# A change to a kernel

A Trainium2 kernel in raw Bass. Each change is traced through the code before it is run; then its result is given, and at the end why.

## The inputs

From the reference program:

~~~python
D_MODEL = 1024
BATCH = 1
SEQ = 256
DEPTH = 2
HEAD_DIM = 64
DIL_PAIRS = ((128, 1), (512, 4), (2048, 16))
N_DIL_GROUPS = len(DIL_PAIRS)
DIL_HEADS_PER_GROUP = 4
DIL_HEADS = N_DIL_GROUPS * DIL_HEADS_PER_GROUP
SB_HEADS = 4
DIL_WIDTH = DIL_HEADS * HEAD_DIM
SB_WIDTH = SB_HEADS * HEAD_DIM
DIL_OUT_WIDTH = DIL_HEADS_PER_GROUP * HEAD_DIM
N_BRANCHES = 2
IN_COLS = 3 * DIL_WIDTH + 3 * SB_WIDTH + N_BRANCHES * D_MODEL
D_FF = 2816
CONV_WIDTH = 3
ROPE_THETA = 500000.0
ROPE_DIM = HEAD_DIM // 4
Q_BLOCK = 128
NORM_EPS = 1e-5
MAX_POS_OFFSET = 4096
MASK_VALUE = -1e30
CHUNK = 64
N_MEM = 256
EPS = 1e-6
NEG_INF = -1e30
H_A = 8
DH_A = 64
D_LAT = 128
H_IDX = 8
DH_IDX = 64
TOPK_MAX = 256
H_B = 4
DH_B = 64
H_C = 16
H_C_KV = 2
G_C = H_C // H_C_KV
DH_C = 64
WINDOW = 128
WIN_CHUNKS = WINDOW // CHUNK
BAND = (WIN_CHUNKS + 1) * CHUNK
H_X = 4
DH_X = 64
D_FF_2 = 4 * D_MODEL
N_BUCKETS = 32
MAX_DIST = 1024
H_BIAS = H_A + H_B + H_C
N_EVEN = (DEPTH + 1) // 2
N_ODD = DEPTH // 2
def setup_inputs(seed=0):
    out = dict(first_inputs(seed))
    for name, value in second_inputs(seed + 1).items():
        if name != "x":
            out[name + "_2"] = value
    return out
def setup_inputs(seed=0):
    import zlib
    import numpy as np
    out = dict(_drawn_inputs(seed))
    spreads = {}
    factors = {'od_sinks_2': 8.0}
    for name, (base, spread) in spreads.items():
        noise = np.random.default_rng([zlib.crc32(name.encode()), seed]).standard_normal(out[name].shape)
        drawn = base * np.exp(spread * noise) if base else spread * noise
        out[name] = __import__('jax').numpy.asarray(drawn.astype(out[name].dtype))
    for name, factor in factors.items():
        out[name] = (out[name] * factor).astype(out[name].dtype)
    return out
~~~

## The kernel

This version passes the check below. Parts that the changes do not touch are left out, as marked.

~~~python
from contextlib import ExitStack
import concourse.bass as bass
import numpy as np
from concourse import mybir
F32 = mybir.dt.float32
F32R = mybir.dt.float32r
BF16 = mybir.dt.bfloat16
I32 = mybir.dt.int32
ALU = mybir.AluOpType
ACT = mybir.ActivationFunctionType
AX = mybir.AxisListType
P = 128
TT = 2
SEQ = TT * P
D = 1024
KD = D // P
DEPTH = 2
# ... lines 18 to 23 left out
NGC = 2 * D // GC
GATE_HALVES = 4 * NGC
# ... lines 26 to 98 left out
    for qt in range(TT):
# ... lines 100 to 129 left out
def build_network(nc, a, out):
# ... lines 131 to 200 left out
        for tt in range(TT):
            plan.group(("ox", l, tt), "dve")
        plan.job(("wo", l), tall(a["xa_wo_2"][l], 0, 2))
        for tt in range(TT):
# ... lines 205 to 233 left out
    with ExitStack() as ctx:
# ... lines 235 to 245 left out
        mhi = sb("mhi", [P, KD, SEQ], F32R)
        mlo = sb("mlo", [P, KD, SEQ], F32R)
# ... lines 248 to 265 left out
        low = sb("low", [P, TT, 16])
        ps = ctx.enter_context(nc.psum_tensor("ps", [P, 8, 512], F32))
# ... lines 268 to 331 left out
        pe_grp = sem("pe_grp")
        grp_act = sem("grp_act")
        first_block_hi = sem("first_block_hi")
        grp_dve = sem("grp_dve")
# ... lines 336 to 353 left out
        wo_out = sem("wo_out")
        at_s = sem("at_s")
        at_t = sem("at_t")
        at_e = sem("at_e")
# ... lines 358 to 422 left out
        def yb(tt, c):
            return 2 * tt + c % 2
        def in2_banks(l, p):
            late = (((4, (6, 2)), (5, (7, 3))), ((1, (1, 3)), (2, (6, 2))))[l % 2]
            return dict(late).get(p, (yb(0, p), yb(1, p)))
        def yxb(tt, c):
            return ((2, 3), (0, 1))[tt][c]
        def y2b(tt, c):
            return 6 * c + tt
        def unit(qt, slot, w, parts, bias, pv, o_bank, o_col, sel_mask=None):
            return dict(qt=qt, slot=slot, w=w, parts=parts, bias=bias, pv=pv, o_bank=o_bank, o_col=o_col, sel=sel_mask)
        def half(i):
            return 64 * (i % 2)
# ... lines 436 to 449 left out
        def head_unit(qt, q, k, nk_of, bias, v, slot, o, masked):
            nk = nk_of(qt)
            return unit(qt, slot, nk, [(0, nk, q(qt), k(nk))], bias(qt, nk), [v(s) for s in range(nk // P)], *o(qt),
# ... lines 453 to 498 left out
        for l in range(DEPTH):
# ... lines 500 to 505 left out
            stages.append((("cross", l), [head_unit(qt, *h) for qt in range(TT) for h in cross_heads()]))
        first_unit, n_units = {}, 0
        units_of = {}
        for k, us in stages:
            for d in us:
                d["wide"] = us[-1]["w"] > SEQ
# ... lines 512 to 517 stand in the diff
        n_copies = {"dve": 0, "act": 0}
        for k, us in stages:
            for i, d in enumerate(us):
                if d["wide"]:
                    eng = ("dve", "act")[i % 2] if i < len(us) - 1 else "dve"
# ... lines 523 to 529 stand in the diff
        low_by_pool = sorted([2 * plan.jobs["w1", l, 1][0] + h for l in range(DEPTH) for h in range(2)] +
                             [2 * plan.jobs["wo", l][0] + 1 for l in range(DEPTH)] + [2 * plan.jobs["w1", l, 0][0] for l in range(DEPTH)])
        def wait_lo(eng, m):
            if m in low_by_pool:
                eng.wait_ge(lo_pool, low_by_pool.index(m) + 1)
            else:
                eng.wait_ge(lo_done, m + 1 - sum(k < m for k in low_by_pool))
        def wait_copied(eng, u):
            by, n = copied_by[u]
            eng.wait_ge(at_yd if by == "dve" else at_ya, n)
        x_after, total = {}, 0
        for key in [k for l in range(DEPTH) for k in (("mix", l), ("ffn", l))] + [("final", 0)] + \
# ... lines 542 to 548 left out
        def wait_product(eng, key, tt, c=1):
            if c == 0 and key in by_columns:
                eng.wait_ge(cols_out, TT * by_columns.index(key) + tt + 1)
            else:
                eng.wait_ge(pe_out, 4 * plan.jobs[key][-1] + 3 + tt)
        def wait_cross_out(eng, l, tt, c):
            if tt == c == 1:
                eng.wait_ge(pe_out, 4 * plan.jobs["wo", l][0] + 4)
            else:
                eng.wait_ge(wo_out, 3 * l + 2 * tt + c + 1)
# ... lines 559 to 564 left out
        def wait_turned(eng, n, f=1):
            eng.wait_ge(pe_out, 4 * n + 3 + f)
# ... lines 567 to 576 left out
        def evs_act2(l, what, j=0):
# ... lines 578 to 581 left out
            place = IN2_ORDER[l % 2].index(j) if what == "in2" else 0
# ... lines 583 to 598 left out
        def sbl(h):
            return mlo[:].rearrange("p b n -> p (b n)")[:, 384 * h:384 * (h + 1)]
# ... lines 601 to 605 left out
            at = first + (768 * (u % 2) if d["wide"] else SEQ * (u % 4))
            return work[:, at:at + d["w"]]
        def scores_of(u, d):
# ... lines 609 to 620 stand in the diff
            at = d["w"] * (u % 2)
            return ps[:, 4 + u // 2 % 2, at:at + d["w"]]
        def pair_width(d):
# ... lines 624 to 635 left out
        def bank_of(key):
            if key[0] == "qk2" and key[2] in (2, 3):
                return 2
# ... lines 639 to 645 stand in the diff
                return (2, 0)[key[2]]
            if key[0] == "o2" and key[1] % 2 == 0 and key[2] >= 2:
                return (6, 2)[key[2] - 2]
            if key[0] == "xm":
                return ((4, 5, 2, 3), (2, 3, 0, 1))[key[2]][key[3]]
            if key[0] == "xx":
                return (4, 5, 0, 1)[key[2]]
            return 4 + plan.groups[key] % 2
        def odd_heads_at(g):
            return o_nat[:, g // 2, 512 * (g % 2):512 * (g % 2) + 512]
        def odd_spread(g):
# ... lines 657 to 672 left out
        def group_ready(eng, key):
            eng.wait_ge(pe_grp, plan.groups[key] + 1)
# ... lines 675 to 719 left out
        def _(pool):
# ... lines 721 to 755 left out
            for l in range(DEPTH):
# ... lines 757 to 770 left out
                if l == DEPTH - 1:
                    pool.wait_ge(pe_grp, plan.groups["mix", l, 3] + 1)
# ... lines 773 to 800 left out
            for l in range(DEPTH):
# ... lines 802 to 818 left out
                else:
# ... lines 820 to 828 left out
                    for g in range(2):
                        blk = slice(2 * g, 2 * g + 2)
                        pool.wait_ge(heads_hi, n_odd + g + 1)
                        nc.gpsimd.tensor_tensor(mlo[:, blk, :], two(odd_heads_at(g)), mhi[:, blk, :].bitcast(F32), ALU.subtract).then_inc(heads_lo, 1)
# ... lines 833 to 867 left out
        def _(pe):
            def half_chunk(n, h, hi, lo, k0, outs, first, final, stream=None, at=(0, 0), middle=None):
                kc, cols, _ = plan.chunks[n]
                kh, m = kc // 2, 2 * n + h
                if stream:
                    place = stream["place"]((k0 + (h + 1) * kh - 1) // 2)
                    stream["need"](place)
# ... lines 875 to 877 left out
                if 0 < m < HL:
                    for tt in range(TT):
                        for k in range(kh):
                            kx, rows_ = k0 + h * kh + k, slice(tt * P, tt * P + P)
# ... lines 882 to 886 left out
                    for tt in range(TT):
                        for k in range(kh):
                            kx, rows_ = k0 + h * kh + k, slice(tt * P, tt * P + P)
# ... lines 890 to 893 left out
                    if stream:
                        stream["turn_to"](place + stream["ahead"])
                    return
                for tt in range(TT):
                    rows_ = slice(tt * P, tt * P + P)
                    for k in range(kh):
                        kx = k0 + h * kh + k
# ... lines 901 to 916 left out
                if stream:
                    stream["turn_to"](place + stream["ahead"])
            def turned_half(n, h, bank0, stream=None):
                m = 2 * n + h
                if stream:
                    place = stream["place"]
                    stream["need"](place(2 * h))
# ... lines 924 to 927 left out
                step = 2 if stream else kh
                for k0 in range(0, kh, step):
                    if stream and k0:
                        stream["need"](place(2 * h + 1))
                    for f in range(2):
                        both, top = ps[:, bank0 + f, :], ps[:, bank0 + f, 0:SEQ]
                        w = slice(f * P, f * P + P)
                        for k in range(k0, k0 + step):
                            kx = kh * h + k
                            nc.tensor.matmul(both, wh[:, k, w], act2[:, kx].rearrange("p i n -> p (i n)"), start=kx == 0, stop=False)
                        if k0 == f == 0:
                            wait_lo(pe, m)
# ... lines 940 to 945 stand in the diff
                for h in range(2):
                    turned_half(n, h, bank0, stream)
            def spread_row(key, l):
# ... lines 949 to 953 left out
            def wide_job(key, hi, lo, banks, n=512, stream=None, before={}, ks=(0, KD // 2), middles={}, skip=0):
                ids = plan.jobs[key]
                for j, i in enumerate(ids):
                    for h in range(2):
                        if 2 * j + h < skip:
                            continue
                        if 2 * j + h in before:
                            before[2 * j + h]()
                        half_chunk(i, h, hi, lo, ks[j], [[(0, n, banks[tt])] for tt in range(TT)], j == 0, j == len(ids) - 1, stream,
                                   middle=middles.get(2 * j + h))
            def column_chunk(n, hi, lo, k0, bank, first, inside=None, last=None):
                for c in range(2):
                    for h in range(2):
# ... lines 967 to 970 left out
                        for tt in range(TT):
                            xh, xl = (t[:, k0 + h, tt * P:tt * P + P] for t in (hi, lo))
                            o = ps[:, bank(tt, c), :]
                            nc.tensor.matmul(o, xh, wh, start=first and h == 0, stop=False)
# ... lines 975 to 987 stand in the diff
                        o = ps[:, bank(tt, c), :]
                        for h in range(2):
                            m = 2 * n + h
# ... lines 991 to 993 left out
                            xh, xl = (t[:, k0 + h, tt * P:tt * P + P] for t in (hi, lo))
# ... lines 995 to 1002 left out
            def tall_job(key, hi, lo, k0, bank, first, final, between=None, stream=None, inside=None, last=None):
                ids = plan.jobs[key]
                for j, i in enumerate(ids):
                    if key == ("w2", DEPTH - 1, NMB - 1) and i == ids[-1]:
                        tile_chunk(i, hi, lo, k0 + 2 * j, bank)
                        continue
                    if key in by_columns and i == ids[-1]:
                        column_chunk(i, hi, lo, k0 + 2 * j, bank, first and j == 0, inside, last)
                        continue
                    outs = [[(0, 512, bank(tt, 0)), (512, 512, bank(tt, 1))] for tt in range(TT)]
                    for h in range(2):
                        half_chunk(i, h, hi, lo, k0 + 2 * j, outs, first and j == 0, final and j == len(ids) - 1, stream)
# ... lines 1015 to 1034 left out
            def stream(tag, l, src, ready, gs=(0, 1, 2, 3), spares=(0, 0, 0), ahead=2, each=False, rest=False):
                turned, waited = [0], [0]
                def turn_to(i):
# ... lines 1038 to 1048 left out
                def need(i):
                    while waited[0] <= i:
                        turn_to(3 if rest and waited[0] == 1 else waited[0] + ahead - 1)
# ... lines 1052 to 1055 left out
                return dict(turn_to=turn_to, need=need, place=gs.index, ahead=ahead)
# ... lines 1057 to 1060 left out
            def attention_steps(key):
                us, u0 = units_of[key], first_unit[key]
                wide_units = us[-1]["w"] > SEQ
# ... lines 1064 to 1071 stand in the diff
                        pe.wait_ge(at_t, u0 + i)
                    for (c0, n, q, k), (c1, _, q1, k1) in zip(pair[0][1]["parts"], pair[1][1]["parts"]):
                        m0 = nc.tensor.matmul(scores_of(*pair[0])[:, c0:c0 + n], q, k, start=True, stop=pair[0][1]["sel"] is None)
                        m1 = nc.tensor.matmul(scores_of(*pair[1])[:, c1:c1 + n], q1, k1, start=True, stop=pair[1][1]["sel"] is None)
                    if pair[0][1]["sel"] is not None:
                        m0, m1 = [nc.tensor.matmul(scores_of(u, d), ident_b[:], d["sel"], start=False, stop=True) for u, d in pair]
                    m0.then_inc(at_s, 1)
                    m1.then_inc(at_s, 1)
                def turn(i):
                    u, d = u0 + i, us[i]
                    pe.wait_ge(at_e, u + 1)
# ... lines 1083 to 1106 left out
                def column_values(i):
# ... lines 1108 to 1111 left out
                    for b in range(n):
                        for u, d in pair:
                            row = half(d["slot"])
# ... lines 1115 to 1117 left out
                def turn_pair(i):
                    if us[i]["joint"]:
                        turn_joint(i)
                    else:
                        turn(i)
                        turn(i + 1)
# ... lines 1124 to 1130 left out
                return scores, turn_pair if not wide_units else turn, values_pair if not wide_units else column_values
            def attention(key, each=None, ahead_of_last=None):
                us = units_of[key]
                wide_units = us[-1]["w"] > SEQ
                scores, turn, values = attention_steps(key)
                n = len(us)
                if wide_units:
                    for i in range(n + WIDE_LAG + 1):
# ... lines 1139 to 1143 left out
                        if WIDE_LAG <= i < n + WIDE_LAG - 1:
                            turn(i - WIDE_LAG)
# ... lines 1146 to 1148 left out
                for i in range(0, n + 2 * PAIR_LAG + 2, 2):
                    if i < n:
                        scores(i)
                    if 2 * PAIR_LAG <= i < n + 2 * PAIR_LAG:
                        turn(i - 2 * PAIR_LAG)
# ... lines 1154 to 1160 left out
            def memory_stream(l):
                return stream("mem", l, o_nat, lambda h: pe.wait_ge(mem_in, 16 * (l + 1)))
            def memory_half(l, which, h, bank, sm=None, middle=None):
                half_chunk(plan.jobs["kv", l, which][0], h, ahi, alo, 0, [[(0, 256, bank)], [(0, 256, bank)]], True, True, sm, (0, 256), middle)
# ... lines 1165 to 1190 left out
            sx = stream("x1", 0, x, lambda h: pe.wait_ge((x_in, x_rest_in)[h], 16))
# ... lines 1192 to 1216 left out
            for l in range(DEPTH):
# ... lines 1218 to 1249 left out
                for j in range(QKV1 // 512):
# ... lines 1251 to 1255 left out
                    wide_job(("in1", l, j), ahi, alo, [yb(0, j), yb(1, j)], stream=sx if j == 0 else None, before=between, skip=int(l == 0 and j == 0))
# ... lines 1257 to 1298 left out
                def turn_shares():
                    bank = group_bank(("y1", l, "a"))
                    pe.wait_ge(spread_ready, l + 1)
                    wait_copied(pe, first_unit["dil", l] + len(units_of["dil", l]) - 1)
# ... lines 1303 to 1306 left out
                def between_heads(i):
                    if 8 + i < GATE_HALVES:
                        gate_half(8 + i)
                    n = len(units_of["dil", l])
                    if i in (n, n + 2):
                        h = (i - n) // 2
                        if h == 0:
                            pe.wait_ge(at_t, first_unit["dil", l] + n)
                        half_chunk(plan.jobs["pb", l][0], h, mhi, mlo, 2, [[(0, 512, yb(tt, 0)), (512, 512, yb(tt, 1))] for tt in range(TT)], True, True,
# ... lines 1316 to 1327 left out
                pe.wait_ge(gate_pre, 2 * NGC * (l + 1))
                sm = stream("mix", l, o_nat, lambda g: pe.wait_ge(mixed, 4 * l + g + 1), ahead=1, each=True)
                tall_job(("pa", l), mhi, mlo, 4, lambda tt, c: 4 + 2 * c + tt, True, True, last=lambda: sm["turn_to"](0))
# ... lines 1331 to 1337 stand in the diff
                    if b:
                        pe.wait_ge(a_sum, g)
                    turned_chunk(na, 6, stream)
# ... lines 1341 to 1343 left out
                def down(b):
                    pe.wait_ge(ulo, NFB * l + b + 1)
                    tall_job(("down", l, b), mhi, mlo, 2 * (b % 4), lambda tt, c: yb(tt, c), b == 0, b == NFB - 1,
                             inside=(lambda: sx["turn_to"](1)) if l + 1 < DEPTH else None)
# ... lines 1348 to 1353 left out
                if l == DEPTH - 1:
                    pe.wait_ge(b_sum, NFB * DEPTH)
                    sm = memory_stream(0)
                    sm["turn_to"](1)
                down(NFB - 2)
                if l == DEPTH - 1:
                    sm["turn_to"](3)
                else:
                    sx = stream("x1", l + 1, x, x_half(x_count("ffn", l)))
                down(NFB - 1)
            for l in range(DEPTH):
                even = l % 2 == 0
                if l == 0:
                    sx = stream("x2", l, x, x_half(x_count("ffn", DEPTH - 1)))
                else:
                    sx = stream("x2", l, x, x_quarters(x_count("ym", l - 1)), each=True)
                memory_half(l, "v", 0, 6, sm)
                sx["turn_to"](1)
                memory_half(l, "v", 1, 6, sm)
# ... lines 1373 to 1431 left out
                def in2_half(p, h):
# ... lines 1433 to 1436 left out
                    half_chunk(plan.jobs["in2", l, j][c], half_of, mhi, mlo, c * (KD // 2), [[(0, n, banks[tt])] for tt in range(TT)],
# ... lines 1438 to 1445 left out
                if even:
# ... lines 1447 to 1449 left out
                    def even_waits(i):
                        if i in EVEN_FILL:
                            in2_half(last, EVEN_FILL.index(i))
# ... lines 1453 to 1464 left out
                    so = stream("o2", l, o_nat, lambda h: pe.wait_ge(o_ready, o_counts["dsa", l]) if h else pe.wait_ge(diff_ready, TT * (l // 2 + 1)),
                                O2_GROUPS[0])
                    attention(("even", l), even_waits)
                else:
                    n_odd = HG * (l // 2)
                    def turn_weights(g):
# ... lines 1471 to 1473 left out
                        if g == 1:
                            pe.wait_ge(at_t, first_unit["odd", l] + len(units_of["odd", l]) - 2)
# ... lines 1476 to 1508 left out
                wide_job(("out2", l, 1), mhi, mlo, [y2b(0, 1), y2b(1, 1)], ks=O2_CHUNKS[l % 2])
                sxx = stream("xx", l, x, x_quarters(x_count("y2", l)), each=True)
                memory_half(l, "k", 0, 2)
                sxx["turn_to"](0)
                memory_half(l, "k", 1, 2, middle=lambda: sxx["turn_to"](3))
                def query(tt, gs):
                    n = plan.jobs["wq", l][0]
                    for g in gs:
# ... lines 1517 to 1524 left out
                        for k in (2 * g, 2 * g + 1):
                            nc.tensor.matmul(o, mhi[:, k, rows_], wh[:, k % 4, :], start=k == 0, stop=False)
                            m0 = nc.tensor.matmul(o, mhi[:, k, rows_], wl[:, k % 4, :], start=False, stop=False)
                            m1 = nc.tensor.matmul(o, mlo[:, k, rows_], wh[:, k % 4, :], start=False, stop=k == KD - 1)
                        if tt == 0:
                            sxx["turn_to"](g + 2)
                            if g == 3:
                                m1.then_inc(q_out, 1)
                        elif g % 2:
                            m0.then_inc(pe_out, 1)
# ... lines 1535 to 1538 left out
                def cross_out(tt, c):
                    n = plan.jobs["wo", l][0]
                    o = ps[:, yxb(tt, c), :]
                    for h in range(2):
# ... lines 1543 to 1546 left out
                        xh, xl = (t[:, h, tt * P:tt * P + P] for t in (mhi, mlo))
                        nc.tensor.matmul(o, xh, wh, start=h == 0, stop=False)
                        m0 = nc.tensor.matmul(o, xh, wl, start=False, stop=False)
                        m1 = nc.tensor.matmul(o, xl, wh, start=False, stop=h == 1)
                        if tt == c == 1:
                            m0.then_inc(pe_out, 1)
# ... lines 1553 to 1558 left out
                def first_up():
                    def turn_to(tt, g):
# ... lines 1561 to 1586 left out
                    for g in range(3):
                        turn_to(0, g)
# ... lines 1589 to 1591 left out
                    turn_to(0, 3)
# ... lines 1593 to 1596 left out
                    turn_to(1, 0)
                    high(1, 0, 2)
                    high(0, 0, 3)
                    turn_to(1, 1)
                    high(1, 0, 3)
                    for g in range(4):
                        high(0, 1, g)
                        if g < 2:
                            turn_to(1, g + 2)
# ... lines 1606 to 1617 left out
                scores, turn, values = attention_steps(("cross", l))
                def both_of(step, p):
                    step(2 * p)
                scores(0)
                scores(2)
# ... lines 1623 to 1631 stand in the diff
                both_of(values, 1)
                both_of(turn, 3)
                both_of(values, 2)
                turn_shares(1)
                both_of(values, 3)
# ... lines 1637 to 1644 left out
                for b in range(NMB):
# ... lines 1646 to 1649 left out
                    if b == NMB - 2 and l + 1 < DEPTH:
                        pe.wait_ge(m_sum, NMB * (l + 1))
                        sm = memory_stream(l + 1)
                        sm["turn_to"](1)
                    if b == NMB - 1 and l + 1 < DEPTH:
                        sm["turn_to"](3)
                    tall_job(("w2", l, b), mhi, mlo, 2 * (b % 4), lambda tt, c: yb(tt, c), b == 0, b == NMB - 1)
        @block.scalar
        def _(act):
# ... lines 1659 to 1664 left out
            def split_half(m_last):
                while n_split[0] <= min(m_last, 2 * NCH - 1):
                    m = n_split[0]
                    n, h = divmod(m, 2)
                    kc, cols, _ = plan.chunks[n]
                    w = kc // 2 * cols
                    if m == 0:
                        act.wait_ge(first_half_in, 16)
                        nc.scalar.copy(whi[:, 0, 512:w], raw[:, 0, 512:w]).then_inc(hi_done, 1)
                        n_split[0] += 1
                        continue
                    elif m == 2:
                        act.wait_ge(second_half_in, 16)
                    elif h == 0 or m in (1, 3):
                        act.wait_ge(landed[n % RAW], plan.landed[n])
                    if m >= HL:
                        act.wait_ge(pe_out, 2 * (m - HL + 1))
                    nc.scalar.copy(whi[:, m % HL, 0:w], raw[:, n % RAW, h * w:h * w + w]).then_inc(hi_done, 1)
                    n_split[0] += 1
# ... lines 1684 to 1713 left out
            def attention(key, each=None):
                us, u0 = units_of[key], first_unit[key]
                n, wide_units = len(us), us[-1]["wide"]
                slots = 2 if wide_units else 4
                def exponents(i):
                    u, d = u0 + i, us[i]
                    act.wait_ge(at_t, u + 1)
                    if u >= slots:
                        act.wait_ge(at_x, u - slots + 1)
                    s = d["slot"]
                    nc.scalar.activation(step_of(1536, u, d), step_of(0, u, d), ACT.Exp, scale=-1.0,
                                         bias=low[:, d["qt"], s:s + 1], accum_out=den[:, d["qt"], s:s + 1]).then_inc(at_e, 1)
# ... lines 1726 to 1781 left out
            for l in range(DEPTH):
                m0 = 2 * plan.jobs["in1", l, 0][0]
# ... lines 1784 to 1789 left out
                f0 = 2 * plan.jobs["gate", l, 0][0]
# ... lines 1791 to 1879 left out
            for l in range(DEPTH):
# ... lines 1881 to 1959 left out
                else:
# ... lines 1961 to 1965 left out
                    def take_heads(g):
                        act.wait_ge(at_o, first_unit["odd", l] + 8 * (g + 1))
# ... lines 1968 to 1972 left out
                    def odd_between(i):
# ... lines 1974 to 1976 left out
                        if i in ODD_SPLITS:
                            split_half(n0 + 2 + ODD_SPLITS.index(i))
# ... lines 1979 to 2021 left out
                us, u0 = units_of["cross", l], first_unit["cross", l]
                for i, d in enumerate(us):
                    u = u0 + i
                    act.wait_ge(at_t, u + 1)
                    act.wait_ge(at_x, u - 3)
                    s = d["slot"]
                    nc.scalar.activation(step_of(1536, u, d), scores_of(u, d), ACT.Exp, scale=-1.0,
                                         bias=low[:, d["qt"], s:s + 1], accum_out=den[:, d["qt"], s:s + 1]).then_inc(at_e, 1)
                def copied(p):
                    u, d = u0 + 2 * p, us[2 * p]
                    act.wait_ge(at_x, u + 2)
                    act.wait_ge(at_o, u - 4)
                    nc.scalar.copy(values_of(u, d, True), turned_pair(u, d)).then_inc(at_ya, 1)
# ... lines 2035 to 2042 left out
                def up_hi(tt, g):
                    key, row = ("xm", l, tt, g), gain_row["xm", l]
                    group_ready(act, key)
                    for b in range(2):
# ... lines 2047 to 2054 stand in the diff
                cross_square(0, 1)
                cross_square(1, 0)
                split_half(n0 + 16)
# ... lines 2058 to 2091 left out
        def _(dve):
# ... lines 2093 to 2103 left out
            def split_half(m_last):
                while n_split[0] <= min(m_last, 2 * NCH - 1):
                    m = n_split[0]
                    if m in low_by_pool:
                        n_split[0] += 1
                        continue
                    n, h = divmod(m, 2)
                    kc, cols, _ = plan.chunks[n]
                    w = kc // 2 * cols
                    dve.wait_ge(hi_done, m + 1)
                    if m == 0:
                        nc.vector.tensor_tensor(wlo[:, 0, 512:w], raw[:, 0, 512:w], whi[:, 0, 512:w].bitcast(F32), ALU.subtract).then_inc(lo_done, 1)
                        n_split[0] += 1
                        continue
                    nc.vector.tensor_tensor(wlo[:, m % HL, 0:w], raw[:, n % RAW, h * w:h * w + w],
                                            whi[:, m % HL, 0:w].bitcast(F32), ALU.subtract).then_inc(lo_done, 1)
                    n_split[0] += 1
# ... lines 2121 to 2128 left out
            def stream_lo(tag, l, hi, lo, row=None, gs=range(4), col=None):
                for g in gs:
                    key = (tag, l, g)
                    hi_ready(key)
                    bank = group_bank(key)
                    at = slice(2 * g, 2 * g + 2)
                    if col is not None:
                        nc.vector.scalar_tensor_tensor(out=lo[:, at, :], in0=two(bank), scalar=col, in1=hi[:, at, :].bitcast(F32),
                                                       op0=ALU.mult, op1=ALU.subtract).then_inc(grp_dve, 1)
                    elif row is None:
                        nc.vector.tensor_tensor(lo[:, at, :], two(bank), hi[:, at, :].bitcast(F32), ALU.subtract).then_inc(grp_dve, 1)
                    else:
                        for b in range(2):
                            ins = nc.vector.scalar_tensor_tensor(out=lo[:, 2 * g + b, :], in0=bank[:, b * SEQ:(b + 1) * SEQ],
                                                                 scalar=gains[:, 2 * g + b, row:row + 1],
                                                                 in1=hi[:, 2 * g + b, :].bitcast(F32), op0=ALU.mult, op1=ALU.subtract)
                        ins.then_inc(grp_dve, 1)
# ... lines 2146 to 2161 left out
            def attention(key, before=None, each=None):
                us, u0 = units_of[key], first_unit[key]
                n, wide_units = len(us), us[-1]["wide"]
                slots = 2 if wide_units else 4
                def joined(i):
                    u, d = u0 + i, us[i]
                    qt, s = d["qt"], d["slot"]
                    dve.wait_ge(at_e, u + 2)
# ... lines 2170 to 2174 left out
                def biased(i):
                    u, d = u0 + i, us[i]
                    dve.wait_ge(at_s, u + 1)
                    if u >= slots:
                        dve.wait_ge(at_e, u - slots + 1)
                    s = d["slot"]
                    nc.vector.tensor_tensor_reduce(out=step_of(0, u, d), in0=scores_of(u, d), in1=d["bias"], scale=1.0,
                                                   scalar=nsink[:, s:s + 1] if key[0] == "odd" else 3e38, op0=ALU.add, op1=ALU.min,
                                                   accum_out=low[:, d["qt"], s:s + 1]).then_inc(at_t, 1)
                if wide_units:
                    for i in range(n + WIDE_LAG):
                        if before:
                            before(i)
# ... lines 2188 to 2198 left out
                for i in range(0, n + 2 * PAIR_LAG, 2):
                    if before:
                        before(i)
                        before(i + 1)
# ... lines 2203 to 2215 left out
            def norm_out(key, first, n, dst, ended, sums=True, outputs=True):
                us, u0 = units_of[key], first_unit[key]
                d = us[first]
                qt, s, bank, col = d["qt"], d["slot"], d["o_bank"], d["o_col"]
# ... lines 2220 to 2231 left out
            def memory_lo(l, n0):
                split_half(n0 + 1)
                stream_lo("mem", l, ahi, alo, row=gain_row["mem", l], gs=(0, 1))
                split_half(n0 + 3)
                stream_lo("mem", l, ahi, alo, row=gain_row["mem", l], gs=(2, 3))
# ... lines 2237 to 2263 left out
            for l in range(DEPTH):
                m0 = 2 * plan.jobs["in1", l, 0][0]
# ... lines 2266 to 2268 left out
                    dve.wait_ge(first_hi, 1)
                    nc.vector.tensor_tensor(wlo[:, 0, 0:512], raw[:, 0, 0:512], whi[:, 0, 0:512].bitcast(F32), ALU.subtract).then_inc(first_lo, 1)
# ... lines 2271 to 2277 stand in the diff
                if l == 0:
                    angles()
# ... lines 2280 to 2296 left out
                f0 = 2 * plan.jobs["gate", l, 0][0]
# ... lines 2298 to 2316 left out
                split_half(f0 + 4)
# ... lines 2318 to 2327 left out
                split_half(f0 + 5)
# ... lines 2329 to 2335 left out
                split_half(f0 + 7)
# ... lines 2337 to 2340 left out
                split_half(f0 + 8)
                gate_out(1)
                split_half(f0 + 10)
                lo_of(("y1", l, "b"), mhi, mlo, 2)
                split_half(f0 + 11)
                if l == 0:
                    dve.wait_ge(mask_in, 16)
                def between(i, after=False):
                    n = len(units_of["dil", l])
                    if i == n and not after:
                        split_half(f0 + 16)
                        dve.wait_ge(at_e, first_unit["dil", l] + n)
                        nc.vector.reciprocal(rden[:, :, 0:HG], den[:, :, 0:HG]).then_inc(share_ready, 1)
                        split_half(f0 + 17)
# ... lines 2355 to 2361 left out
                    split_half(f0 + heads_split(i, 15))
# ... lines 2363 to 2371 left out
                def mix(g):
# ... lines 2373 to 2378 left out
                dve.wait_ge(at_o, first_unit["dil", l] + len(units_of["dil", l]))
                nc.vector.tensor_tensor(attended, ps[:, 6, :], shares, ALU.mult).then_inc(o_ready, 2)
                split_half(f0 + GATE_HALVES + 4)
                dve.wait_ge(attended_hi, l + 1)
                nc.vector.tensor_tensor(blocks(mlo, 4), attended, blocks(mhi, 4).bitcast(F32), ALU.subtract).then_inc(attended_lo, 1)
# ... lines 2384 to 2391 left out
                mix(0)
                mix(1)
                stream_lo("mix", l, mhi, mlo, gs=(0,))
                gate_a(1, 0)
                n = gate_a(1, 1)
                stream_lo("mix", l, mhi, mlo, gs=(1,))
                split_half(f0 + GATE_HALVES + 5)
# ... lines 2399 to 2406 stand in the diff
                        xs = x[:, tt, 512 * j:512 * j + 512]
                        ins = nc.vector.tensor_tensor(xs, xs, ps[:, yb(tt, j), :], ALU.add)
                    ins.then_inc(x_ready, 1)
# ... lines 2410 to 2413 left out
                stream_lo("xf", l, ahi, alo, row=gain_row["xf", l], gs=(0, 1))
# ... lines 2415 to 2417 left out
                stream_lo("xf", l, ahi, alo, row=gain_row["xf", l], gs=(2, 3))
                split_half(n0 + 7)
                dve.wait_ge(x_ready, x_count("mix", l))
# ... lines 2421 to 2456 left out
                def low_up(b):
# ... lines 2458 to 2460 left out
                    nc.vector.tensor_tensor(blocks(mlo, 2 * (b % 4)), ut, blocks(mhi, 2 * (b % 4)).bitcast(F32), ALU.subtract).then_inc(ulo, 1)
# ... lines 2462 to 2483 left out
                for c in range(2):
# ... lines 2485 to 2490 left out
                    if l + 1 < DEPTH:
                        stream_lo("x1", l + 1, ahi, alo, row=gain_row["x1", l + 1], gs=(c,))
# ... lines 2493 to 2570 left out
            for l in range(DEPTH):
# ... lines 2572 to 2693 left out
                if even:
                    nlam = small[:, 7, 2:3]
                    n0 = 2 * plan.jobs["out2", l, 0][0]
                    def diff_out(qt):
                        dve.wait_ge(at_o, first_unit["even", l] + 4 * HB - 2 + 2 * qt)
# ... lines 2699 to 2702 left out
                    def even_between(i):
# ... lines 2704 to 2709 left out
                        if i in DIFF_OUTS:
                            diff_out(DIFF_OUTS.index(i))
                        if i in DIFF_SUMS:
                            qt = DIFF_SUMS.index(i)
                            dve.wait_ge(diff_sq, TT * (l // 2) + qt + 1)
                            total = small[:, 2 + qt, 0:HB]
                            link(nc.vector.tensor_reduce(total, heads_of(o_nat, qt, 0, HB, P), AX.X, ALU.add))
                            nc.vector.tensor_scalar(total, total, P * EPS2, None, ALU.add).then_inc(diff_sum, 1)
                        if i == 34:
                            stream_lo("o2", l, mhi, mlo, gs=(2,), col=sub_col)
                    attention(("even", l), each=even_between)
                else:
                    n_odd = HG * (l // 2)
                    def sink_args(part):
                        heads = slice(8 * part, 8 * part + 8)
                        dve.wait_ge(at_t, first_unit["odd", l] + 16 * (part + 1))
                        nc.vector.tensor_tensor(small[:, 14:16, heads], low[:, :, heads], nsink[:, heads].unsqueeze(1).to_broadcast([P, TT, 8]),
                                                ALU.subtract).then_inc(sink_arg, 1)
                    def weights(part):
                        heads = slice(8 * part, 8 * part + 8)
                        r = rden[:, :, heads]
                        dve.wait_ge(at_e, first_unit["odd", l] + 16 * (part + 1))
# ... lines 2732 to 2740 left out
                    def heads_low(g):
                        dve.wait_ge(heads_hi, n_odd + g + 1)
                        nc.vector.tensor_tensor(blocks(mlo, 2 * g), odd_heads_at(g), blocks(mhi, 2 * g).bitcast(F32),
                                                ALU.subtract).then_inc(heads_lo, 1)
                    def odd_between(i):
# ... lines 2746 to 2757 left out
                        if i in ODD_LOWS:
                            split_half(n0 + 1 + ODD_LOWS.index(i))
# ... lines 2760 to 2764 left out
                if even:
                    stream_lo("o2", l, mhi, mlo, gs=(g1,), col=sub_col)
# ... lines 2767 to 2769 left out
                    stream_lo("o2", l, mhi, mlo, gs=(g2,))
                    split_half(n0 + 4)
                    stream_lo("o2", l, mhi, mlo, gs=(g3,))
# ... lines 2773 to 2782 left out
                stream_lo("xx", l, mhi, mlo, row=gain_row["xx", l], gs=(0,))
                split_half(n0 + 11)
                stream_lo("xx", l, mhi, mlo, row=gain_row["xx", l], gs=(1, 2, 3))
# ... lines 2786 to 2793 left out
                split_half(n0 + 12)
                us, u0 = units_of["cross", l], first_unit["cross", l]
# ... lines 2796 to 2802 stand in the diff
                    dve.wait_ge(at_o, u - 4)
                    nc.vector.tensor_copy(values_of(u, d, True), turned_pair(u, d)).then_inc(at_yd, 1)
# ... lines 2805 to 2813 left out
                def weights_out(tt):
                    dve.wait_ge(at_e, u0 + HX * (tt + 1))
# ... lines 2816 to 2824 left out
                def cross_lo(tt):
                    dve.wait_ge(cross_high, TT * l + tt + 1)
                    nc.vector.tensor_tensor(cross_block(mlo, tt), by_block(cross_heads_at(tt)), cross_block(mhi, tt).bitcast(F32),
# ... lines 2828 to 2852 left out
                    ins.then_inc(grp_dve, 1)
                query_out()
                lows(0)
# ... lines 2856 to 2869 stand in the diff
                cross_lo(1)
                split_half(n0 + 15)
# ... lines 2872 to 2900 left out
                for b in range(NMB):
# ... lines 2902 to 2917 left out
                    nc.vector.tensor_tensor(blocks(mlo, 2 * (b % 4)), ut, blocks(mhi, 2 * (b % 4)).bitcast(F32), ALU.subtract).then_inc(m_lo, 1)
# ... lines 2919 to 2948 left out
~~~

## The check

Each version is built for the chip and then run in the instruction-level simulator with its race detector on. The run must end, and the outputs must be finite and agree with the reference within bounds. A version can fail by a data race, a semaphore race, a deadlock, NaN or inf, wrong values, a read of memory that it has not written, or a refusal by the build. The simulator fills memory that was never written with NaN and refuses most reads of bytes that still belong to an earlier tile. The race detector takes semaphore waits and drains, with what follows from them, as order. Queue order serves between TensorE's matmuls and transposes, except in the row-tile case below; on another engine it does not order a compute instruction's write after an earlier compute instruction's read, whatever the distance. It also counts as data races, when nothing orders them, two engines on one PSUM bank and 32-partition quadrant, reads included; two matmuls from different row tiles of one tiling mode into one bank and quadrant; and two Pool instructions in which different Q7 cores both read or both write the same 16 partitions, the cores being counted from each operand's start partition. A wait on an engine's compute instruction covers its earlier compute instructions. Most reads of SBUF or PSUM bytes last written under another tensor's name are refused, padding included.

## Change 1, to the kernel above

~~~diff
--- before.py
+++ after.py
@@ -512,6 +512,7 @@
                 d["deep"] = k[0] == "cross"
                 d["joint"] = k[0] == "even" and d["slot"] < 2 * HB
                 d["columns"] = k[0] in ("odd", "cross")
+                d["bank"] = (0, 2, 6, 0)[us.index(d) // 2] + us.index(d) % 2 if d["deep"] else None
             first_unit[k], units_of[k] = n_units, us
             n_units += len(us)
         copied_by = []
@@ -523,7 +524,7 @@
                 elif k[0] == "even":
                     eng = "act" if d["joint"] or d["qt"] else "dve"
                 else:
-                    eng = (("dve", "dve", "act", "dve") if d["deep"] else ("act", "dve", "dve", "dve"))[i // 2 % 4]
+                    eng = (("dve", "dve", "dve", "act") if d["deep"] else ("act", "dve", "dve", "dve"))[i // 2 % 4]
                 n_copies[eng] += d["wide"] or i % 2 == 0
                 copied_by.append((eng, n_copies[eng]))
         n_joint = 2 * HB * TT // 2
@@ -609,12 +610,12 @@
             if d["wide"]:
                 return ps[:, 2 * (u % 2):2 * (u % 2) + 2, :].rearrange("p b n -> p (b n)")[:, 0:d["w"]]
             if d["deep"]:
-                return ps[:, u % 4, 0:d["w"]]
+                return ps[:, d["bank"], 0:d["w"]]
             if d["columns"]:
                 return ps[:, ((0, 1), (7, 3))[u // 2 % 2][u % 2], 0:d["w"]]
             return ps[:, u % 2, 0:d["w"]]
-        def scores_pair(u):
-            return ps[:, u % 4:u % 4 + 2, 0:SEQ]
+        def scores_pair(d):
+            return ps[:, d["bank"]:d["bank"] + 2, 0:SEQ]
         def turned(u, d):
             if d["wide"]:
                 return ps[:, 4:6, :].rearrange("p b n -> p (b n)")[:, 0:d["w"]]
@@ -639,7 +640,7 @@
             if key[0] == "qkx" and key[2] == 2:
                 return 5
             if key[0] == "ox":
-                return key[2]
+                return 2 + key[2]
             if key[0] == "y1" and key[2] == "b":
                 return 6
             if key[0] == "o2" and key[1] % 2 and key[2] < 2:
@@ -940,6 +941,8 @@
                         for k in range(k0, k0 + step):
                             kx = kh * h + k
                             mm = nc.tensor.matmul(top, wl[:, k, w], act2[:, kx, 0], start=False, stop=kx == KD - 1)
+                        if stream and k0 == f == h == 0:
+                            stream["turn_to"](3)
                         if k0 + step == kh:
                             mm.then_inc(pe_out, 1)
             def turned_chunk(n, bank0, stream=None):
@@ -975,13 +978,13 @@
                             if last and c == h == 1 and tt == 0:
                                 last()
                             nc.tensor.matmul(o, xh, wl, start=False, stop=False)
+                            if inside and c == tt == 1 and h == 0:
+                                inside()
                             mm = nc.tensor.matmul(o, xl, wh, start=False, stop=h == 1)
                             if c == 1:
                                 mm.then_inc(pe_out, 1)
                             elif h == 1:
                                 mm.then_inc(cols_out, 1)
-                        if inside and c == 1 and h == 0:
-                            inside()
             def tile_chunk(n, hi, lo, k0, bank):
                 for tt in range(TT):
                     for c in range(2):
@@ -1064,8 +1067,8 @@
                 def scores(i):
                     pair = [(u0 + i + j, us[i + j]) for j in range(2)]
                     if pair[0][1]["deep"]:
-                        if i >= 4:
-                            pe.wait_ge(at_e, u0 + i - 2)
+                        if i == 6:
+                            pe.wait_ge(at_e, u0 + 2)
                     elif pair[0][1]["columns"]:
                         pe.wait_ge(at_t, u0 + max(i - 2, 0))
                     elif u0 + i:
@@ -1331,7 +1334,7 @@
                 sm["turn_to"](1)
                 sf = stream("xf", l, x, x_half(x_count("mix", l)), rest=True)
                 wide_job(("out1", l, 0), mhi, mlo, [yb(0, 0), yb(1, 0)], stream=sm,
-                         middles={1: lambda: sm["turn_to"](2)}, before={2: lambda: sm["turn_to"](3)})
+                         middles={1: lambda: sm["turn_to"](3)})
                 wide_job(("out1", l, 1), mhi, mlo, [yb(0, 1), yb(1, 1)], before={2: lambda: sf["turn_to"](1)})
                 def up(b, stream=None):
                     g, (na, nb) = NFB * l + b, plan.jobs["up", l, b]
@@ -1623,9 +1626,10 @@
                 turn_query(1)
                 pe.wait_ge(grp_dve, plan.by_number[plan.groups["qkx", l, 2]][2])
                 scores(4)
+                both_of(turn, 0)
                 scores(6)
-                both_of(turn, 0)
                 both_of(turn, 1)
+                pe.wait_ge(at_e, first_unit["cross", l] + 5)
                 both_of(values, 0)
                 both_of(turn, 2)
                 turn_shares(0)
@@ -2047,8 +2051,8 @@
                         ins = nc.scalar.activation(ahi[:, 2 * g + b, tt * P:tt * P + P], ps[:, bank_of(key), b * P:b * P + P], ACT.Copy,
                                                    scale=gains[:, 2 * g + b, row:row + 1])
                     ins.then_inc(grp_act, 1)
-                copied(2)
                 cross_hi(0)
+                copied(3)
                 split_half(n0 + 15)
                 cross_hi(1)
                 cross_square(0, 0)
@@ -2271,7 +2275,7 @@
                 for g in range(4):
                     if l == 0 or g >= 2:
                         stream_lo("x1", l, ahi, alo, row=gain_row["x1", l], gs=(g,))
-                    split_half(m0 + ((0, 1, 3, 5) if l == 0 else (0, 1, 4, 5))[g])
+                    split_half(m0 + (0, 1, 3, 5)[g])
                 for tt in range(TT):
                     squares(("x1", l), lambda tt: x[:, tt, :], D, (tt,), junk2)
                     split_half(m0 + 6 + tt)
@@ -2399,8 +2403,9 @@
                 after(n)
                 mix(2)
                 mix(3)
+                split_half(f0 + GATE_HALVES + 6)
+                stream_lo("mix", l, mhi, mlo, gs=(2, 3))
                 split_half(f0 + GATE_HALVES + 7)
-                stream_lo("mix", l, mhi, mlo, gs=(2, 3))
                 def add_out(j):
                     for tt in range(TT):
                         product(("out1", l, j), tt)
@@ -2796,7 +2801,7 @@
                 def lows(p):
                     u, d = u0 + 2 * p, us[2 * p]
                     dve.wait_ge(at_s, u + 2)
-                    nc.vector.tensor_reduce(low[:, d["qt"], d["slot"]:d["slot"] + 2], scores_pair(u), AX.X, ALU.min).then_inc(at_t, 2)
+                    nc.vector.tensor_reduce(low[:, d["qt"], d["slot"]:d["slot"] + 2], scores_pair(d), AX.X, ALU.min).then_inc(at_t, 2)
                 def copied(p):
                     u, d = u0 + 2 * p, us[2 * p]
                     dve.wait_ge(at_x, u + 2)
@@ -2856,14 +2861,14 @@
                 query_turned()
                 lows(1)
                 lows(2)
+                copied(0)
                 lows(3)
                 weights_out(0)
-                copied(0)
                 copied(1)
                 shares_out(0)
                 scale_heads(0)
+                copied(2)
                 weights_out(1)
-                copied(3)
                 cross_lo(0)
                 shares_out(1)
                 scale_heads(1)
~~~

### Trace

1. Diff, hunk by hunk.
 - `d["bank"]`: cross units 0..7 get banks 0,1,2,3,6,7,0,1.
 - `copied_by`: cross pairs 0..3 are copied by dve,dve,dve,act.
 - `scores_of` and `scores_pair` use `d["bank"]`.
 - `bank_of` for `ox`: banks 0,1 become 2,3.
 - `turned_half`: an early `turn_to(3)`.
 - `column_chunk`: `inside()` moves before the last h==0 matmul of c==tt==1.
 - Deep `scores`: only i==6 waits, for `at_e >= u0+2`.
 - `out1`: `sm` turns groups 2 and 3 in middle 1.
 - PE cross order changes, with a new `at_e` wait at u0+5.
 - ACT: `copied(2)` becomes `copied(3)`, after `cross_hi(0)`.
 - DVE: `x1` splits become 0,1,3,5 for both layers; `split_half(+6)`, then mix lows, then `+7`; cross copies are reordered.

2. Does `us.index(d)` build and give the right index? Earlier dicts already hold the extra key `bank`, so lengths differ and no AP comparison is reached; `d` then matches by identity. Non-cross units take `None`. Pairs stay in adjacent banks, so `bank:bank + 2` is in range (6:8 at most). It builds.

3. Copy counts. DVE issues `copied(0)`, `copied(1)`, `copied(2)`, matching counts +1,+2,+3. ACT issues `copied(3)` with +1 on `at_ya`. `wait_copied` matches. The destination reuse guard in `copied(3)` is `act.wait_ge(at_o, u - 4)` = u0+2, so pair 0's values are finished, and the same distance serves every pair.

4. Score banks. `scores(0)` uses 0,1 and `scores(2)` uses 2,3. `scores(4)` uses 6,7 with no `at_e` wait. Could old contents of 6,7 still be in use? `y2b(tt,1)` put out2 there, and x is rebuilt from it before the `xx` turns. The wait on `grp_dve` for `qkx` 2 also covers earlier DVE work, `query_out()` included. The query's own banks are in left-out lines. `scores(6)` returns to 0,1 after `at_e >= u0+2`, so exponents 0 and 1 are done, and each followed its `at_t`. Closed for the printed users.

5. Values banks. The o_bank of cross is left out. The added wait `first_unit + 5` finishes exponent 4, which reads bank 6. `turn` on units 4,5 waits for `at_e` u0+6 before `values(2)`, which frees bank 7. This fits o_bank 6+qt, but the unseen line is not relied on.

6. Can the cross order deadlock?
 - DVE: `lows(2)` needs `scores(4)`, which is ungated by exponents. `copied(0)` needs `at_x` u0+2, and PE's turn of pair 0 comes before `scores(6)`.
 - `lows(3)` needs `at_s` u0+8; `scores(6)` needs only `at_e` u0+2.
 - Exponent 4 needs `at_t` u0+5 and `at_x` u0+1; both arrive before PE's new wait. Exponent 7 needs `at_x` u0+4, from turn pair 1.
 - `copied(2)` follows `scale_heads(0)`, which needs values pairs 0 and 1. PE issues `values(1)` before `values(2)`.
 - ACT `cross_hi(0)` needs `scale_heads(0)`; then `copied(3)` needs turn pair 3, which PE issues before `values(2)`. `weights_out(1)` follows `copied(2)` and feeds `turn_shares(1)`, then `values(3)` uses ACT's copy.
 No cycle appears.

7. The `ox` banks. `turn_shares(0)` writes bank 2 and `turn_shares(1)` bank 3. Exponents 2 and 3 are covered by at_e u0+5, so the writes are clean. Who uses these banks next? `yxb(tt, c)` is `((2, 3), (0, 1))[tt][c]`: `cross_out(0,0)` writes bank 2, `cross_out(0,1)` bank 3. Before the change, `ox` lay in 0,1, which only `cross_out(1,·)` reused.

8. Bank 2: `ox` 0 is consumed on DVE (`plan.group(("ox", l, tt), "dve")`), in `shares_out(0)`, which comes before `cross_lo(0)`. `cross_out(0,0)` reads `mlo` of tile 0 in `xl`, so it must follow `cross_lo(0)`, and a wait on it covers `shares_out(0)`. Closed.

9. Bank 3: `ox` 1 is consumed by `shares_out(1)`. DVE issues `weights_out(1)`, `cross_lo(0)`, `shares_out(1)`, `scale_heads(1)`. The wait that lets tile 0 multiply is satisfied by `cross_lo(0)`, ahead of `shares_out(1)`. Does anything else hold `cross_out(0,1)`? `values(3)` depends on ACT's `copied(3)` and not on `shares_out(1)`. The weights of `wo` are split no later than `split_half(n0 + 12)` or by Pool, if numbering runs out2 (8 halves), kv, wq, wo. `wo_out` numbering gives the order (0,0),(0,1),(1,0),(1,1), so tile 1's lows, which would imply `shares_out(1)`, are waited for only later. Lines 1637 to 1644 and 1543 to 1546 are left out and could hold another wait, but no hunk adds one. On printed dependences, PE's write to bank 3 and DVE's read of bank 3 are unordered. The Trainium skill's PSUM page says TensorE write and VectorE read on one bank and quadrant must be guarded by semaphore.

10. `turned_half`: the old `need(place(1))` with `rest=True` already turned to 3 at k0=2 of h==0, before any `pe_out` of that half. The new call is only one pass of f earlier. Its bank reuse needs groups 0 and 1 read, which `stream_lo("xf", ..., gs=(0, 1))` does independently. No cycle.

11. `inside()`: its transposes go to group banks, not into the open `yb` accumulations. The c==0 product is complete and `cols_out` is raised, so DVE can add it. Closed.

12. `out1`: `turn_to(3)` in half 1 waits for mix 2 and 3. DVE did `split_half(+5)` and the lows of groups 0,1 before `mix(2)`. The later `split_half(+6)` depends on slots of older halves. Asking for less before the lows of 2,3 only loosens it.

13. `x1`, l=1: half m0+4 is split after group 3 instead of group 2. Group 3 is turned by half 1, needing m0+1 only. No starvation.

14. Weighing: numbers and progress look sound. The open fault is bank 3, where `ox` tile 1 now shares a bank with `cross_out(0,1)` while DVE's order puts its read after the signal releasing tile 0. A wait in the left-out PE lines could still close it. The forecast is a data race on that PSUM bank.

Verdict before the run: it fails with a data race (chance of passing: 38 in 100).

### Result

The version failed with a data race.

~~~text
PsumBankConflict: PSUM bank conflict (core 0): DVE READ(ps) and the earlier PE WRITE(ps) both use PSUM bank 3, partitions 0-31, and nothing orders them: the earlier instruction is PE instruction #4504 and engine DVE is only synchronized with PE instructions through #4488.
Prior Instruction I-6498 :  PE Matmult out=[dt.float32@ps_set+1536:[[4096, 128], [1, 512]]] in=[dt.float32r@whi_set+3584:[[4096, 128], [1, 512]], dt.float32r@mlo_set+256:[[2048, 128], [1, 128]]] start_tensor_calc=False stop_tensor_calc=True tile_size=(128, 128) tile_position=(0, 0)  update:S[wo_out]++1
Current Instruction I-14078 : DVE TensorCopy wait:S[pe_grp]>=91 out=[dt.float32@o_nat_set+1536:[[2048, 128], [1, 256]]] in=[dt.float32@ps_set+1536:[[4096, 128], [1, 256]]]  update:S[grp_dve]++1
~~~

## Trying a fix

Step 9 found this. DVE's TensorCopy of `ox` 1 (`pe_grp` >= 91) and PE #4504, the h=1 tile-0 matmul of `cross_out(0, 1)` that raises `wo_out`, both use offset 1536, bank 3; DVE is synchronized only through PE #4488.

~~~diff
--- before.py
+++ after.py
@@ -641,5 +641,5 @@
                 return 5
             if key[0] == "ox":
-                return 2 + key[2]
+                return 2 - key[2]
             if key[0] == "y1" and key[2] == "b":
                 return 6
~~~

`ox` 0 stays in bank 2, released before `cross_out(0, 0)`. `ox` 1 moves to bank 1, whose next printed writer, `cross_out(1, 1)`, needs `cross_lo(1)`, after `shares_out(1)`. Unit 7's scores also lie in bank 1, but `both_of(turn, 3)` waits for their exponent before `turn_shares(1)`. No semaphore count changes. A fault that this one hid, later in the layer or in the unseen lines, remains the main risk. Chance of passing: 84 in 100.

The patched version passed the check.

The run confirms that bank 1 serves for `ox` 1 in the simulator; the version was not run on a chip. The patch cures the fault by moving the result, adds no wait, and gives up only the placing of `ox` 1 in bank 3: bank 1 is where `ox` 1 lay before the change. That the TensorCopy takes `ox` 1, and that `cross_out(1, 1)` waits for `cross_lo(1)`, rests partly on left-out lines. No hunk was tested alone.

## Why change 1 failed

Before the change `ox` lay in banks 0 and 1, which `cross_out` overwrites only for tile 1. Those products read `mlo` from `cross_lo(1)`, which DVE issues after `shares_out(1)`. The change put `ox` 1 in bank 3, which `cross_out(0, 1)` writes. That product needs only `cross_lo(0)`, which DVE issues before the read of `ox` 1 in `shares_out(1)`.

The Trainium skill's PSUM page asks for a semaphore between a TensorE write and a VectorE read on one bank and quadrant. On a chip (not run) they can collide, with status 1004 and wrong data, or the product simply overwrites the shares. Both are harmful.

The trace in hindsight. The forecast was right. Step 9 decided it: "PE's write to bank 3 and DVE's read of bank 3 are unordered".

Step 7 is false in "which only `cross_out(1,·)` reused": `xm` tile 1 groups 2 and 3 also take banks 0 and 1, in the patched version too.

Step 9 is false in "`wo_out` numbering gives the order (0,0),(0,1),(1,0),(1,1)": `wo_out` counts three products per layer, and (1,1) raises `pe_out`. Neither touches the finding.

Step 9 guessed the weight numbering and left open a wait in unprinted lines; the message shows that none orders the pair. Steps 4 and 5 rested partly on left-out banks, and step 13's "needing m0+1 only" on left-out transposes. The passing run met no fault there.

To carry over. When a PSUM result moves to another bank, find the other users of that bank and quadrant, before and after it. Check tile by tile that the moved result's write is ordered after the last earlier use, and that the next writer is ordered after the read of the moved result.
